# A change to a kernel

A Trainium2 kernel in raw Bass. Each change is traced through the code before it is run; then its result is given, and at the end why.

## The inputs

From the reference program:

~~~python
D_MODEL = 1024
BATCH = 1
SEQ = 256
DEPTH = 2
N_EVEN = (DEPTH + 1) // 2
N_ODD = DEPTH // 2
A_QK_DIM = 64
A_V_DIM = 2 * A_QK_DIM
A_WIDTH = D_MODEL // 2
A_HEADS = A_WIDTH // A_V_DIM
ROPE_DIM = A_QK_DIM // 4
ROPE_THETA = 500000.0
Q_BLOCK = 128
B_WIDTH = D_MODEL // 2
B_HEADS = 8
B_HEAD_DIM = B_WIDTH // B_HEADS
CONV_WIDTH = 4
LRU_C = 8.0
IN_WIDTH = 3 * A_WIDTH + 2 * B_WIDTH
POOL_WINDOWS = (2, 4, 8, 16)
POOL_GROUPS = len(POOL_WINDOWS)
POOL_GROUP_DIM = D_MODEL // POOL_GROUPS
FFN_DIM = 2816
N_EXPERTS = 8
TOP_K = 2
EXPERT_DIM = 3584
NORM_EPS = 1e-6
SUBLN_EPS = 1e-5
DEPTH_2 = 1
GRID_W = 64
CTX_LEN = 256
CHUNK = 64
F_TINY = 1e-30
DN_HEADS = 4
DN_DK = 128
DN_DV = 128
DN_QK = DN_HEADS * DN_DK
DN_V = DN_HEADS * DN_DV
CONV_K = 3
HG_HEADS = 4
HG_DK = 128
HG_DV = 128
HG_K = HG_HEADS * HG_DK
HG_V = HG_HEADS * HG_DV
N_GROUPS = 4
EXPERTS_PER_GROUP = 8
N_EXPERTS_2 = N_GROUPS * EXPERTS_PER_GROUP
TOP_K_IN_GROUP = 2
D_EXPERT = D_MODEL // 2
MOE_BLOCK = 128
def setup_inputs(seed=0):
    out = dict(first_inputs(seed))
    for name, value in second_inputs(seed + 1).items():
        if name != "x":
            out[name + "_2"] = value
    return out
def setup_inputs(seed=0):
    import zlib
    import numpy as np
    out = dict(_drawn_inputs(seed))
    spreads = {}
    factors = {'rg_ba': 8.0,
     'rg_bx': 8.0,
     'ctx_2': 4.888,
     'c_ctx_2': 8.0,
     'b_ada_2': 3.017,
     'g_mix_2': 8.0,
     'g_ffn_2': 5.401,
     'g_final_2': 7.408,
     'dn_norm_g_2': 8.0,
     'hg_norm_g_2': 8.0,
     'b_router_grp_2': 8.0,
     'b_router_exp_2': 35.772}
    for name, (base, spread) in spreads.items():
        noise = np.random.default_rng([zlib.crc32(name.encode()), seed]).standard_normal(out[name].shape)
        drawn = base * np.exp(spread * noise) if base else spread * noise
        out[name] = jnp.asarray(drawn.astype(out[name].dtype))
    for name, factor in factors.items():
        out[name] = (out[name] * factor).astype(out[name].dtype)
    return out
~~~

## The kernel

This version passes the check below. Parts that the changes do not touch are left out, as marked.

~~~python
import math
from contextlib import ExitStack
import numpy as np
import concourse.bass as bass
from concourse import mybir
F32 = mybir.dt.float32
ALU = mybir.AluOpType
ACT = mybir.ActivationFunctionType
AX = mybir.AxisListType
P = 128
D = 1024
KC = D // P
S = 256
NT = S // P
H = 4
EPS = 1e-6
# ... lines 17 to 20 left out
UW = 512
# ... lines 22 to 27 left out
C_ID, C_ONE, C_LE, C_GE, C_IOTA = 0, 128, 256, 384, 512
# ... lines 29 to 37 left out
    at, out = 0, {}
# ... lines 39 to 42 left out
OFF_A, NA = row_offsets(ROWS_A)
OFF_B, NB = row_offsets(ROWS_B)
# ... lines 45 to 52 stand in the diff
        ("Sg_sum", 1), ("attX_sum", 1), ("og_sum", 1), ("f_proj", 1), ("hz_proj", 1), ("gate_proj", 1),
        ("kdT_ready", 1), ("Sg_sum", 1), ("attX_sum", 1), ("og_sum", 1), ("o_ss", 1), ("gate_proj", 3), ("br", 8),
        ("grow_sum", 1), ("y2_ready", 2), ("grow_sum", 1), ("logits_ready", 1), ("rank2_sum", 1)],
    "ve_mixer1": [("eps_ready", 1), ("cols_ready", 1), ("lam_dot", 1), ("nl_ready", 1), ("qk_copied", 4),
# ... lines 57 to 63 stand in the diff
        ("qF_ready", 1)],
    "ve_hgrn2": [("y_gated", 1), ("lb_shift", 1), ("kk_ready", 1), ("f_parts", 1), ("gg_ready", 1), ("kd_ready", 1),
        ("hv_ready", 1), ("qe_ready", 1), ("Sg_ready", 1), ("attX_ready", 1), ("og_ready", 1), ("kk_ready", 1),
# ... lines 67 to 73 stand in the diff
        ("kTok_ready", 1), ("q_sq", 1), ("q_rs", 1)],
# ... lines 75 to 79 left out
def constants():
# ... lines 81 to 104 left out
    band = np.zeros((S, 4, S), np.float32)
# ... lines 106 to 110 left out
def build(nc, ins, out):
    ctx = ExitStack()
    with ctx:
# ... lines 114 to 128 left out
        def inc(name):
            if name not in shared:
                return sem(name)
            k = emitted[name] = emitted.get(name, 0) + 1
            group, value = place[name, k]
            emitted[group] = emitted.get(group, 0) + 1
            assert emitted[group] == value, (name, k)
            return sem(group)
        def at(name, value):
            if name not in shared:
                return sem(name), value
            group, total = place[name, value]
            return sem(group), total
        def sb(name, shape):
            return ctx.enter_context(nc.sbuf_tensor(name, shape, F32))
        ring = sb("ring", [P, NSLOT, SLOT])
        res = sb("res", [P, NT, D])
# ... lines 146 to 155 left out
        ps = ctx.enter_context(nc.psum_tensor("ps", [P, 8, 512], F32))
# ... lines 157 to 180 left out
        def bank(b, *dims):
            v = ps[:, b, :]
            if len(dims) == 2:
                v = ps[:, b, 0:dims[0] * dims[1]].rearrange("p (a b) -> p a b", a=dims[0])
            return v
        ident = table[:, C_ID:C_ID + P]
# ... lines 187 to 193 left out
        def colA(name, i=0, n=1):
            o = OFF_A[name][0] + i
            return pA[:, o:o + n]
# ... lines 197 to 199 left out
        def over(ap, n):
            shape = list(ap.shape)
            return ap[..., None].to_broadcast(shape + [n])
        def rep(ap, m):
            return ap[:, None, :].to_broadcast([P, m, ap.shape[-1]])
        xn = area(0, NT, D)
# ... lines 206 to 229 left out
        hTx = hT[:, :, 0:S]
# ... lines 231 to 233 left out
        poolT = area(5120, KC, S)
# ... lines 235 to 249 left out
        facc = area(7168, NT, D)
        ss, ms, lnv, rstd = sm(NT), sm(NT), sm(NT), sm(NT)
        lamv = area(16924, 4, 64)
        lams = sm(8)
# ... lines 254 to 267 left out
        mod = sm(48, 2)
        scT = [v[:, :].rearrange("p (k c) -> p k c", c=32) for v in (rowsA, rowsB)]
        gA, gC, gM = sm(KC), sm(KC), sm(KC)
# ... lines 271 to 277 left out
        hTc = hT[:, :, S:2 * S]
        cres = facc
        fgrow = area(15360, D)
# ... lines 281 to 324 left out
        frow = area(16384, D)
        dg2 = area(17408, KC, P)
        glrow = area(10240, D)
# ... lines 328 to 341 left out
        plan = [("win%d" % i, *cols("w_in_even", 512 * i), done)
                for i, done in enumerate((("qk_proj", 2), ("qk_proj", 4), ("v_proj", 1), ("xb_proj", 1), ("gb_proj", 1)))]
        plan += [("ada%d" % i, *cols("w_ada_2", 512 * i), ("ada", i // 4 + 1)) for i in range(12)]
        plan += [("wout%d" % i, *cols("w_out_even", 512 * i), ("y_ready", i + 1)) for i in range(2)]
        FU = [(u * UW, min(UW, FFN - u * UW)) for u in range(-(-FFN // UW))]
        for u, (f0, n) in enumerate(FU):
            seen = (f0 + n) // P
# ... lines 349 to 356 stand in the diff
        U1 = F1 // UW
        UNITS = E1 * U1
        number = {e[0]: i for i, e in enumerate(plan)}
        COL = {"k": 512, "v": 1024, "q": 0, "zd": 1536, "hq": 2064, "f0": 2576, "hi": 3600, "f1": 3088, "hz": 4112,
               "gd0": 4624, "gd1": 5136, "gh0": 5648, "gh1": 6160}
        READ = {"k": ("S_ready", 8), "v": ("S_ready", 8), "q": ("S_ready", 8), "zd": ("zd_proj", 1), "hq": ("hq_proj", 1),
                "hi": ("hi_proj", 1), "f0": ("f_proj", 1), "f1": ("f_proj", 2), "hz": ("hz_proj", 1),
                "gd0": ("gate_proj", 1), "gd1": ("gate_proj", 2), "gh0": ("gate_proj", 3), "gh1": ("gate_proj", 4)}
# ... lines 365 to 394 left out
        def _(sp):
            def load(i, before):
                _, src, k, n, _ = entry(i)
# ... lines 398 to 403 left out
            def stream_units(x, R, first):
                def fetch(t, e, w, j):
                    s_ = 3 * (w % 2) + t
                    name, k = (("moe_wg", KC), ("moe_wu", KC), ("moe_wd", 4))[t]
                    src = ins[name][0][e, :, j * UW:(j + 1) * UW] if t < 2 else ins[name][0][e, j * UW:(j + 1) * UW, :]
# ... lines 409 to 448 left out
            def stream_pairs(x, R, first):
                def load_pair(p, need):
                    for part, w in enumerate([ins[n][0] for n in ("w_exp_gate_2", "w_exp_up_2", "w_exp_down_2")]):
                        if part == 0 and need is not None:
                            sp.wait_ge(*at("m2_g", need))
                        if part == 1 and need is not None:
                            sp.wait_ge(*at("m2_u", need))
                        if part == 2 and need is not None:
                            sp.wait_ge(*at("m2_dn", need))
                        for j in range(2):
                            s_ = 3 * j + part
                            if first[s_] and need is None:
                                sp.wait_ge(*at(first[s_][0], first[s_][1]))
                            dst = ring[:, s_, :].rearrange("p (k n) -> p k n", k=KC if part < 2 else 4)
# ... lines 463 to 468 left out
            def overflow_pairs():
                sp.wait_ge(*at("rounds2_ready", 1))
                rounds = sp.value_load(rounds_i[1][0:1, 0:1], min_val=1, max_val=8)
                with sp.If(rounds > 1):
                    sp.wait_ge(*at("m2_dn", PAIRS))
                    with sp.Fori(1, rounds) as r:
                        stream_pairs("x", r * PAIRS, [None] * NSLOT)
                        sp.wait_ge(*at("m2_dn", r * PAIRS + PAIRS))
                        sp.sem_inc(sem("rounds_streamed"), 1)
            before = [None] * NSLOT
            for i in range(len(plan)):
                if i == 1:
                    sp.wait_ge(*at("rows_in", 16 * (len(ROWS_A) + len(ROWS_B))))
                    sp.wait_ge(*at("x_in", 16))
                    sp.wait_ge(*at("table_in", 16))
                load(i, before[i % NSLOT])
                before[i % NSLOT] = plan[i][4]
# ... lines 486 to 488 left out
            for i in range(P2, M2):
                load(i, before[i % NSLOT])
# ... lines 491 to 499 stand in the diff
            def take(name):
                i = number[name]
                _, src, k, n, _ = entry(i)
# ... lines 503 to 522 left out
            def ada_cols(g):
# ... lines 524 to 526 left out
                for m in range(4):
                    last = nc.tensor.transpose(ps[:, (7, 4, 7)[g], m * P:(m + 1) * P], modrow[:, g % 2, m * P:(m + 1) * P], ident)
# ... lines 529 to 534 stand in the diff
                                                   xn[:, t, c * P:(c + 1) * P], ident)
                    if c % 2:
                        last.then_inc(inc("xnT_ready"), 1)
# ... lines 538 to 544 left out
            def units_round(x, R):
# ... lines 546 to 570 left out
                def expert(e, b, n0, h0):
                    x_ = xgT[:, b, 0:KC * C1].rearrange("p (k c) -> p k c", k=KC)
# ... lines 573 to 619 left out
            def pairs_round(x, R):
# ... lines 621 to 645 left out
                def pair(p, b):
                    x_ = xgT[:, b, :].rearrange("p (k c) -> p k c", k=KC)
# ... lines 648 to 690 left out
            def routed_units():
# ... lines 692 to 695 left out
                chain(ps[:, 7, 2 * E:3 * E], [(ones, seli[:, 0, 0:E]), (ones, seli[:, 1, 0:E])]).then_inc(inc("rank1_sum"), 1)
# ... lines 697 to 704 left out
            norm_T(0)
            pe.wait_ge(*at("rows_in", 16 * (len(ROWS_A) + len(ROWS_B))))
# ... lines 707 to 712 stand in the diff
                for m in range(4):
                    last = chain(ps[:, b + m // 2, (m % 2) * S:(m % 2 + 1) * S],
                                 [(w[:, k, m * P:(m + 1) * P], hTx[:, k, :]) for k in range(KC)])
# ... lines 716 to 737 left out
            for qt in range(NT):
# ... lines 739 to 758 left out
                last.then_inc(inc("wT_ready"), 1)
# ... lines 760 to 763 left out
                last.then_inc(inc("o_ready"), 1)
# ... lines 765 to 770 left out
                last.then_inc(inc("oT_ready"), 1)
# ... lines 772 to 778 left out
            last.then_inc(inc("gates_ready"), 1)
            ada_cols(2)
            pe.wait_ge(*at("mod_part", 3))
            for part in range(2):
                if part:
                    pe.wait_ge(*at("rec_ready", 1))
                for n in range(2):
# ... lines 786 to 790 left out
                    if part:
# ... lines 792 to 797 stand in the diff
                    u, j = chunks[n]
                    if j == 0:
                        g_, u_ = take("fg%d" % u), take("fu%d" % u)
                    last = mlp_up(g_, u_, j, n, S, hTx)
                if n >= 1:
# ... lines 803 to 805 left out
                    for t in range(NT):
                        for c in range(2):
                            last = mm(ps[:, 4 + 2 * t + c, :], actb[:, (n - 1) % 4, t * P:(t + 1) * P],
# ... lines 809 to 830 stand in the diff
            last.then_inc(inc("logits_ready"), 1)
            routed_units()
            w = take("k")
# ... lines 834 to 841 stand in the diff
            w = take("v")
# ... lines 843 to 941 left out
            def value(s_, d):
# ... lines 943 to 1099 left out
            pe.wait_ge(*at("dg_ready", 1))
# ... lines 1101 to 1105 left out
            for n in range(2):
                w = take("wo%d" % n)
                for t in range(NT):
                    last = chain(ps[:, 4 + 2 * n + t, :], [(mg[:, k, t * P:(t + 1) * P], w[:, k, :]) for k in range(KC)])
# ... lines 1110 to 1120 stand in the diff
            last.then_inc(inc("logits_ready"), 1)
            routed_pairs()
        @block.vector
        def _(ve):
            V = nc.vector
            def done(ins_, name="ve_step"):
                count[name] = count.get(name, 0) + 1
                ins_.then_inc(inc(name), 1)
                ve.wait_ge(*at(name, count[name]))
            def norm(i, src=res):
# ... lines 1131 to 1148 stand in the diff
                nT[0] += 1
                done(last, name)
            def top(E, lg_, m, oh):
                done(V.tensor_reduce(m, lg_, AX.X, ALU.max))
                done(V.tensor_tensor(oh, lg_, over(m, E), ALU.is_equal))
# ... lines 1154 to 1320 left out
            for qt in range(NT):
# ... lines 1322 to 1341 left out
                ve.wait_ge(*at("o_ready", qt + 1))
# ... lines 1343 to 1349 left out
                ve.wait_ge(*at("oT_ready", qt + 1))
# ... lines 1351 to 1359 left out
            done(V.tensor_tensor(gt, gt, gbF, ALU.mult), "gelu_in")
            ve.wait_ge(*at("rg_sig", 1))
            done(V.tensor_tensor(rg_r, rg_r, over(nl3, S), ALU.mult), "log_a")
# ... lines 1363 to 1366 left out
            done(V.tensor_scalar(rg_u, rg_u, -1.0, 0.0, ALU.mult, ALU.max), "one_minus")
# ... lines 1368 to 1374 left out
            done(V.scalar_tensor_tensor(mixT[:, 4:8, :], rg_h, 0.5, gel, ALU.mult, ALU.mult), "rec_ready")
            for n in range(2):
                ve.wait_ge(*at("y_ready", n + 1))
# ... lines 1378 to 1383 stand in the diff
            NFC = FFN // P
# ... lines 1385 to 1390 left out
            for t in range(NT):
# ... lines 1392 to 1414 stand in the diff
            norm_modulate(hTc, gC, mod[:, 0:8, 1], "hTc_ready")
            norm(4)
            norm_copy(2, colA("ln_ffn_odd", 0, 8))
            ve.wait_ge(*at("logits_ready", 1))
            done(V.tensor_copy(lgt[:, :, 0:E1], ps[:, 6, 0:NT * E1].rearrange("p (t e) -> p t e", t=NT)))
            route(1, E1, C1, lgt[:, :, 0:E1], None)
            gain = colA("ln_ffn_odd", 0, 8)
            def copy1(x_):
                C = C1
                for b in range(2):
                    last = V.tensor_tensor(x_[:, 4 * b:4 * b + 4, :], bank(5 + b, 4, C), over(gain[:, 4 * b:4 * b + 4], C), ALU.mult)
# ... lines 1426 to 1436 stand in the diff
            done(V.memset(xraw[:, :, :, S + 1:S + 2], 0.0))
            def conv(dst, c0, n):
                for m in range(4):
                    last = V.tensor_scalar(dst(m), xraw[:, m, 0:n, 0:S], colB("dn_conv_2", c0 + m), None, ALU.mult)
# ... lines 1441 to 1526 left out
            def value(s_, d):
# ... lines 1528 to 1649 left out
            for c in range(4):
                ve.wait_ge(*at("br", c + 1))
                gate = gd0[:, 2 * c:2 * c + 2, :] if c < 2 else sgt[:, 2 * c:2 * c + 2, :]
                done(V.tensor_tensor(mg[:, 2 * c:2 * c + 2, :], bank(4 + c, 2, S), gate, ALU.mult), "br_read")
            for c in range(4):
# ... lines 1655 to 1660 stand in the diff
                for t in range(NT):
                    done(V.tensor_tensor(sgt[:, 2 * (2 * n + t):2 * (2 * n + t) + 2, :], bank(4 + 2 * n + t, 2, S),
# ... lines 1663 to 1672 stand in the diff
            done(V.tensor_tensor(lg36, ps[:, 6, 0:NT * 36].rearrange("p (t e) -> p t e", t=NT), rep(brt, NT), ALU.add))
# ... lines 1674 to 1676 left out
            done(V.tensor_tensor(gdf, grp, over(gmx, 4), ALU.subtract), "grp_shift")
# ... lines 1678 to 1687 left out
            def copy2(x_):
                C = P
                for b in range(2):
                    for k in range(4):
                        c = 4 * b + k
                        last = V.tensor_scalar(x_[:, c, :], ps[:, 2 + b, k * C:(k + 1) * C], gM[:, c:c + 1],
# ... lines 1694 to 1706 stand in the diff
                return nc.scalar.activation(*a, **k)
            def done(ins_, name="ac_step"):
# ... lines 1709 to 1723 stand in the diff
                ac.wait_ge(*at("rounds%d_ready" % i, 1))
            def units_round(x, R):
                G_ = E1 + 1
                def turned(g, b):
# ... lines 1728 to 1730 left out
                    act(un_GcT[:, b, 4:6, :], ps[:, 5:7, 4 * C1:512], ACT.Copy).then_inc(inc("m1_gcT"), 1)
                gate = flat[:, 0:3 * S].rearrange("p (r m n) -> p r m n", r=3, m=2)[:, :, 0, :]
                turned(0, 0)
                with ac.Fori(0, E1 // 2) as p:
                    for b in range(2):
# ... lines 1736 to 1745 left out
                        act(ysb[:, 0:3 * S], flat[:, 3 * 512:3 * 512 + 3 * S], ACT.Copy).then_inc(inc("m1_y"), 1)
# ... lines 1747 to 1752 left out
            def pairs_round(x, R):
                G_ = PAIRS + 1
                def turned(g, b):
                    ac.wait_ge(*at("m2_gath", R * G_ + g + 1))
                    act(GcT[:, b, :, :], ps[:, 7, 0:NT * P].rearrange("p (t q) -> p t q", t=NT), ACT.Copy).then_inc(inc("m2_gcT"), 1)
                turned(0, 0)
                with ac.Fori(0, PAIRS // 2) as q:
                    for b in range(2):
# ... lines 1761 to 1765 left out
                        act(pr_actT, ps[:, 0, :].rearrange("p (c q) -> p c q", c=4), ACT.Copy).then_inc(inc("m2_aT"), 1)
                        turned(p + 1, 1 - b)
                        ac.wait_ge(*at("m2_dn", n))
                        act(ysb.rearrange("p (c n) -> p c n", c=2), ps[:, 4:6, :], ACT.Copy).then_inc(inc("m2_y"), 1)
# ... lines 1770 to 1775 left out
            ac.dma_start(rowsA[OFF_A["ln_mix_even"][0]:8, :], ins["ln_mix_even"][0].rearrange("(r d) -> r d", d=P)).then_inc(inc("rows_in"), 16)
# ... lines 1777 to 1782 left out
            for name, n in ROWS_B:
                o = OFF_B[name][0]
                v = ins[name] if name == "c_ctx_2" else ins[name][0]
# ... lines 1786 to 1793 stand in the diff
            done(act(nl2, nl, ACT.Exp, scale=-1.0))
            done(act(nl2, nl2, ACT.Ln, bias=1.0), "nl_ln")
# ... lines 1796 to 1799 left out
            done(last, "c_silu")
# ... lines 1801 to 1806 stand in the diff
                    if i >= 2:
                        ac.wait_ge(*at("ada_cols", i - 1))
                    act(modrow[:, i % 2, :], ps[:, 5 + i % 2, :], ACT.Copy).then_inc(inc("mod_row"), 1)
            ac.wait_ge(*at("hT_ready", 1))
            for qt in range(NT):
                nk = P * (qt + 1)
                ac.wait_ge(*at("s_shifted", qt + 1))
                done(act(sc[:, :, 0:nk], sc[:, :, 0:nk], ACT.Exp, scale=0.125), "s_exp")
                mod_rows(qt, qt + 1)
                ac.wait_ge(*at("o_ms", qt + 1))
                done(act(o4c, o4b, ACT.Ln))
# ... lines 1818 to 1823 stand in the diff
            for m in range(4):
# ... lines 1825 to 1850 stand in the diff
            ac.wait_ge(*at("vc_conv", 1))
            done(act(vc, vc, ACT.Silu), "vc_ready")
            ac.wait_ge(*at("qc_conv", 1))
            done(act(qc, qc, ACT.Silu))
# ... lines 1855 to 1860 stand in the diff
            done(act(spa, spa, ACT.Ln, bias=1.0), "sp_ln")
            ac.wait_ge(*at("k_ss", 1))
            done(act(sq, ps[:, 0:4, :], ACT.Ln, bias=epsc))
            done(act(sq, sq, ACT.Exp, scale=-0.5), "k_rs")
# ... lines 1865 to 1885 left out
            def turned(s_, d):
                ac.wait_ge(*at("At_ready", 2 * s_ + d + 1))
                act(WK[s_ % 2][d][1], banks(s_, d)[1], ACT.Copy).then_inc(inc("At_copied"), 1)
            def product(s_, d, l):
                g = s_ % 2
                ac.wait_ge(*at("P%d_ready" % g, level_count(s_, d, l)))
                act(WK[g][d][6], banks(s_, d)[0], ACT.Copy).then_inc(inc("P%d_copied" % g), 1)
            def key(s_, d):
                ac.wait_ge(*at("wT_dn", 2 * s_ + d + 1))
                act(WK[s_ % 2][d][2], banks(s_, d)[0], ACT.Copy, scale=-1.0).then_inc(inc("nw_ready"), 1)
# ... lines 1896 to 1907 left out
            ac.wait_ge(*at("S_ready", 8))
# ... lines 1909 to 1914 stand in the diff
            ac.wait_ge(*at("lb_shift", 1))
# ... lines 1916 to 1921 left out
            for d in range(2):
# ... lines 1923 to 1925 left out
                for h in range(H):
                    for dst, sign in ((ff, 1.0), (kk, -1.0)):
# ... lines 1928 to 1933 stand in the diff
                ac.wait_ge(*at("gg_ready", d + 1))
                end = 2 * S - 1 if d == 0 else S
                for h in range(H):
                    last = act(Wd[:, h, :], ggc[:, h, :], ACT.Exp, scale=-1.0, bias=ggc[:, h, end - S:end - S + 1])
                done(last, "kd_exp")
                done(act(eg, ggx, ACT.Exp), "eg_exp")
                if d == 1:
                    ac.wait_ge(*at("hz_proj", 1))
                    for h in range(H):
                        last = act(zh[:, h, :].rearrange("p (c r) -> p c r", r=4), permuted(ps[:, 4 + h // 2, (h % 2) * S:(h % 2 + 1) * S]), ACT.Silu)
# ... lines 1944 to 1949 stand in the diff
                    ac.wait_ge(*at("Wd_ready", 8 * d + l + 1))
                    w_ = W2[l % 2].rearrange("p h (n s b) -> p (h n) s b", s=2, b=1 << l)
                    act(w_[:, :, 1 - d, :], w_[:, :, 1 - d, :], ACT.Exp)
                    act(w_[:, :, d, :], w_[:, :, d, :], ACT.Exp, scale=-1.0).then_inc(inc("W_exp"), 1)
            ac.wait_ge(*at("og_ready", 2))
            done(act(rs, og, ACT.Square), "o_sq")
# ... lines 1956 to 1961 stand in the diff
                done(act(sgt[:, 4 * i:4 * i + 4, :], ps[:, 2 * (i % 2):2 * (i % 2) + 2, :].rearrange("p b (h q) -> p (b h) q", h=2),
# ... lines 1963 to 1977 stand in the diff
            po.dma_start(res[:, :, :], ins["x"][0].rearrange("(t p) d -> p t d", p=P)).then_inc(inc("x_in"), 16)
            po.dma_start(table[:, :], ins["k_table"]).then_inc(inc("table_in"), 16)
            po.dma_start(const1, ins["k_table1"]).then_inc(inc("table1_in"), 16)
# ... lines 1981 to 1986 stand in the diff
                for h in range(8):
                    o = 64 * (h % 2)
                    po.dma_start(wgate[o:o + 64, g, h // 2, o:o + 64], ins[name][0, h]).then_inc(inc("wgate_in"), 16)
            po.wait_ge(*at("act_ready", 1))
            po.dma_start(cres, ins["ctx_2"][0].rearrange("(t p) d -> p t d", p=P)).then_inc(inc("ctx_in"), 16)
            po.dma_start(rw1, ins["router_w"][0].rearrange("(k p) e -> p k e", p=P)).then_inc(inc("router1_in"), 16)
            po.dma_start(brow, ins["pool_scale"].to_broadcast([P, D])).then_inc(inc("pool_scale_in"), 16)
            po.dma_start(fgrow, ins["final_g"][None, :].to_broadcast([P, D])).then_inc(inc("fgrow_in"), 16)
            po.dma_start(wba[:, :, :], ins["w_in_2"][0, :, 2048:2064].rearrange("(k p) n -> p k n", p=P)).then_inc(inc("wba_in"), 16)
            po.dma_start(alog, ins["dn_a_log_2"][0].rearrange("a b -> (a b)")[None, :].to_broadcast([P, 8])).then_inc(inc("dt_in"), 16)
            po.dma_start(dtb, ins["dn_dt_bias_2"][0].rearrange("a b -> (a b)")[None, :].to_broadcast([P, 8])).then_inc(inc("dt_in"), 16)
            po.wait_ge(*at("bg_ready", 1))
            po.wait_ge(*at("vTok_ready", 1))
            po.wait_ge(*at("kTok_ready", 1))
            po.wait_ge(*at("qF_ready", 1))
            def offs(s_, d, l):
                g = s_ % 2
                if l <= 2:
                    po.wait_ge(*at("At_copied", 2 * s_ + d + 1))
                else:
                    po.wait_ge(*at("P%d_ready" % g, level_count(s_, d, l - 2)))
                G.tensor_tensor(WK[g][d][2 + l % 2], WK[g][d][1], rep(level_mask(l, d == 0), 4), ALU.mult)\
                    .then_inc(inc("Aoff%d_ready" % g), 1)
            def key_decayed(s_, d):
                g, t = s_ % 2, TILE[d][s_]
                po.wait_ge(*at("T%d_ready" % g, t_count(s_, d, 0)))
                G.tensor_tensor(WK[g][d][0], kTok[:, t, :, :], over(bg[:, t, 4 * d:4 * d + 4], P), ALU.mult)
            def key_to_end(s_, d):
                g, t = s_ % 2, TILE[d][s_]
                po.wait_ge(*at("Aoff%d_ready" % g, level_count(s_, d, 6)))
                po.wait_ge(*at("eR", 2 * s_ + d + 1))
# ... lines 2018 to 2020 left out
            def value_scaled(s_, d):
                g, t = s_ % 2, TILE[d][s_]
                po.wait_ge(*at("P%d_ready" % g, level_count(s_, d, 5)))
# ... lines 2024 to 2045 left out
            for d in range(2):
                for l in range(8):
# ... lines 2048 to 2054 left out
                    g_ = ggx.rearrange("p h (n c) -> p (h n) c", c=2 * b)
# ... lines 2056 to 2072 left out
def kernel(**inputs):
# ... lines 2074 to 2076 left out
    arrays, ins = {}, {}
    given = {name: inputs[name] for name in NAMES}
    given.update(constants())
    for name, a in given.items():
        a = np.ascontiguousarray(a)
        arrays["in_" + name] = a
        ins[name] = nc.dram_tensor("in_" + name, a.shape, mybir.dt.from_np(a.dtype), kind="ExternalInput").ap()
# ... lines 2084 to 2087 left out
~~~

## The check

Each version is built for the chip and then run in the instruction-level simulator with its race detector on. The run must end, and the outputs must be finite and agree with the reference within bounds. A version can fail by a data race, a semaphore race, a deadlock, NaN or inf, wrong values, a read of memory that it has not written, or a refusal by the build. The simulator fills memory that was never written with NaN and refuses most reads of bytes that still belong to an earlier tile.

## Change 1, to the kernel above

~~~diff
--- before.py
+++ after.py
@@ -45,8 +45,8 @@
 SHARED = {
     "pe_mixer1": [("colsT_ready", 1), ("qk_proj", 4), ("v_proj", 1), ("xb_proj", 1), ("gb_proj", 1),
         ("rot_ready", 1), ("scores_ready", 1), ("wT_ready", 1), ("o_ready", 1), ("oT_ready", 1), ("scores_ready", 1),
-        ("wT_ready", 1), ("o_ready", 1), ("oT_ready", 1), ("gates_ready", 1), ("y_ready", 2), ("pool_ready", 1),
-        ("pool_y", 1), ("logits_ready", 1), ("rank1_sum", 1)],
+        ("wT_ready", 1), ("o_ready", 1), ("oT_ready", 1), ("gates_ready", 1), ("y_ready", 2), ("pool_ready", 4),
+        ("pool_y", 4), ("logits_ready", 1), ("rank1_sum", 1)],
     "pe_deltanet": [("k_proj", 4), ("v2_proj", 4), ("q_proj", 1), ("ba_proj", 1), ("k_ss", 1), ("gcs_sum", 1),
         ("kT_ready", 1), ("vT_ready", 1), ("q_ss", 1)],
     "pe_hgrn2": [("zd_proj", 1), ("o_ss", 1), ("hq_proj", 1), ("f_proj", 1), ("hi_proj", 1), ("kdT_ready", 1),
@@ -57,7 +57,7 @@
         ("v_copied", 1), ("xb_copied", 1), ("xc_ready", 1), ("rope_done", 1), ("s_shifted", 1), ("w_ready", 1),
         ("wT_copied", 1), ("o_copied", 1), ("o_ms", 1), ("o_normed", 1), ("o_copied", 1), ("s_shifted", 1),
         ("w_ready", 1), ("wT_copied", 1), ("o_copied", 1), ("o_ms", 1), ("o_normed", 1), ("o_copied", 1),
-        ("gelu_in", 1), ("log_a", 1), ("one_minus", 1), ("rec_ready", 1), ("poolT_copied", 1),
+        ("gelu_in", 1), ("log_a", 1), ("one_minus", 1), ("rec_ready", 1), ("poolT_copied", 4),
         ("hTc_ready", 1), ("sel1_ready", 1), ("top1_diff", 1), ("rounds1_ready", 1)],
     "ve_deltanet": [("kraw", 1), ("kc_conv", 1), ("vraw", 1), ("vc_conv", 1), ("qraw", 1), ("qc_conv", 1),
         ("g_pre", 1), ("gdec_ready", 1), ("gcs_ready", 1), ("bg_ready", 1), ("kF_ready", 1), ("vTok_ready", 1),
@@ -67,7 +67,7 @@
         ("f_parts", 1), ("gg_ready", 1), ("kd_ready", 1), ("qe_ready", 1), ("Sg_ready", 1), ("attX_ready", 1),
         ("og_ready", 1), ("y_gated", 1), ("dg_ready", 1), ("br_read", 4), ("mg_ready", 1), ("dg_ready", 1),
         ("grp_shift", 1), ("sel2_ready", 1), ("top2_diff", 1), ("rounds2_ready", 1)],
-    "ve_end": [("result", 1)],
+    "ve_end": [("result", 2)],
     "ac_mixer1": [("lam_exp", 1), ("nl_ln", 1), ("c_silu", 1), ("gb_copied", 1), ("s_exp", 1), ("o_rstd", 1),
         ("s_exp", 1), ("o_rstd", 1), ("gelu_tanh", 1), ("rg_sig", 1), ("rg_exp", 1), ("rg_sqrt", 1), ("top1_exp", 1)],
     "ac_deltanet": [("k_sq", 1), ("vc_ready", 1), ("ba_read", 1), ("sp_ln", 1), ("k_rs", 1), ("egc_ready", 1),
@@ -349,8 +349,8 @@
             plan += [("fg%d" % u, *cols("ffn_wg", f0, n), ("gu_ready", seen)),
                      ("fu%d" % u, *cols("ffn_wu", f0, n), ("gu_ready", seen)),
                      ("fd%d" % u, *rows("ffn_wd", f0, n // P), ("down_done", seen))]
-        plan += [("band", ins["k_band"].rearrange("(k p) g t -> p k (g t)", p=P), NT, 4 * S, ("pool_ready", 1))]
-        plan += [("poolw", ins["pool_w"][0].rearrange("g (k p) n -> p (g k) n", p=P), 8, S, ("pool_y", 1))]
+        plan += [("band", ins["k_band"].rearrange("(k p) g t -> p k (g t)", p=P), NT, 4 * S, ("pool_ready", 4))]
+        plan += [("poolw", ins["pool_w"][0].rearrange("g (k p) n -> p (g k) n", p=P), 8, S, ("pool_y", 4))]
         while len(plan) % NSLOT:
             plan.append(("pad%d" % len(plan), None, 0, 0, ("down_done", 1)))
         M1 = len(plan)
@@ -491,9 +491,10 @@
                 before[i % NSLOT] = entry(i)[4]
             stream_pairs("m", 0, before)
             overflow_pairs()
-            sp.wait_ge(*at("result", 1))
-            sp.dma_start(out[0].rearrange("(t p) d -> p t d", p=P), res[:, :, :]).then_inc(inc("out_stored"), 16)
-            sp.wait_ge(*at("out_stored", 16))
+            for t in range(NT):
+                sp.wait_ge(*at("result", t + 1))
+                sp.dma_start(out[0, t * P:(t + 1) * P, :], res[:, t, :]).then_inc(inc("out_stored"), 16)
+            sp.wait_ge(*at("out_stored", 16 * NT))
         @block.tensor
         def _(pe):
             mm = nc.tensor.matmul
@@ -529,6 +530,7 @@
                 last.then_inc(inc("ada_cols"), 1)
             def norm_T(i, x_at=None):
                 pe.wait_ge(*at("xn_ready", (i if x_at is None else x_at) + 1))
+                pe.wait_ge(*at("xn_act", (i if x_at is None else x_at) + 1))
                 for c in range(KC):
                     for t in range(NT):
                         last = nc.tensor.transpose(ps[:, c // 2, (c % 2) * S + t * P:(c % 2) * S + (t + 1) * P],
@@ -707,6 +709,7 @@
             nc.tensor.transpose(ps[:, 7, 0:NA], rowsA[0:NA, :], ident[0:NA, 0:NA])
             nc.tensor.transpose(ps[:, 7, 128:128 + NB], rowsB[0:NB, :], ident[0:NB, 0:NB]).then_inc(inc("colsT_ready"), 1)
             pe.wait_ge(*at("hT_ready", 1))
+            pe.wait_ge(*at("hT_act", 1))
             pe.wait_ge(*at("cols_ready", 1))
             for b, name in ((4, "win0"), (0, "win1")):
                 w = take(name)
@@ -792,6 +795,7 @@
                         last.then_inc(inc("y_ready"), 1)
             norm_T(1)
             pe.wait_ge(*at("hT_ready", 2))
+            pe.wait_ge(*at("hT_act", 2))
             chunks = [(u, j) for u, (f0, n) in enumerate(FU) for j in range(n // P)]
             for n in range(len(chunks) + 1):
                 if n < len(chunks):
@@ -809,22 +813,26 @@
                                       d_[:, j, c * 512:(c + 1) * 512], start=(n == 1), stop=(n == len(chunks)))
                     last.then_inc(inc("down_done"), 1)
             pe.wait_ge(*at("xn_ready", 3))
+            pe.wait_ge(*at("xn_act", 3))
             w = take("band")
             for c in range(KC):
                 last = chain(ps[:, c // 2, (c % 2) * S:(c % 2 + 1) * S],
                              [(xn[:, t, c * P:(c + 1) * P], w[:, t, (c // 2) * S:(c // 2 + 1) * S]) for t in range(NT)])
-            last.then_inc(inc("pool_ready"), 1)
-            pe.wait_ge(*at("poolT_copied", 1))
+                if c % 2:
+                    last.then_inc(inc("pool_ready"), 1)
             w = take("poolw")
-            for t in range(NT):
-                for g in range(4):
+            for g in range(4):
+                pe.wait_ge(*at("poolT_copied", g + 1))
+                for t in range(NT):
                     last = chain(ps[:, 4 + 2 * t + g // 2, (g % 2) * S:(g % 2 + 1) * S],
                                  [(poolT[:, 2 * g + k, t * P:(t + 1) * P], w[:, 2 * g + k, :]) for k in range(2)])
-            last.then_inc(inc("pool_y"), 1)
+                last.then_inc(inc("pool_y"), 1)
             norm_T(2, 3)
             pe.wait_ge(*at("hTc_ready", 1))
+            pe.wait_ge(*at("hTc_act", 1))
             norm_T(3, 4)
             pe.wait_ge(*at("hT_ready", 3))
+            pe.wait_ge(*at("hT_act", 3))
             pe.wait_ge(*at("router1_in", 16))
             for t in range(NT):
                 last = chain(ps[:, 6, t * E1:(t + 1) * E1], [(hTx[:, k, t * P:(t + 1) * P], rw1[:, k, :]) for k in range(KC)])
@@ -834,8 +842,9 @@
             pe.wait_ge(*at("res_ready", 4))
             for m in range(4):
                 chain(ps[:, 4 + m, S:2 * S], [(w[:, k, m * P:(m + 1) * P], hT[:, k, S:2 * S]) for k in range(KC)])
-            norm_T(4, 6)
+            norm_T(4, 5)
             pe.wait_ge(*at("hT_ready", 4))
+            pe.wait_ge(*at("hT_act", 4))
             for m in range(4):
                 chain(ps[:, 4 + m, 0:S], [(w[:, k, m * P:(m + 1) * P], hTx[:, k, :]) for k in range(KC)])\
                     .then_inc(inc("k_proj"), 1)
@@ -1110,11 +1119,12 @@
                 last.then_inc(inc("y2_ready"), 1)
             pe.wait_ge(*at("grow_ready", 1))
             pe.wait_ge(*at("dg_ready", 2))
-            norm_T(5, 7)
+            norm_T(5, 6)
             for i in range(2):
                 last = mm(ps[:, 4 + i, :], ones, dg2[:, 4 * i:4 * i + 4, :], start=True, stop=True)
             last.then_inc(inc("grow_sum"), 1)
             pe.wait_ge(*at("hT_ready", 5))
+            pe.wait_ge(*at("hT_act", 5))
             pe.wait_ge(*at("router2_in", 64))
             for t in range(NT):
                 last = chain(ps[:, 6, t * 36:(t + 1) * 36], [(hTx[:, k, t * P:(t + 1) * P], wre[:, k, :]) for k in range(KC)])
@@ -1131,18 +1141,22 @@
                 ve.wait_ge(*at("sumsq", i + 1))
                 done(V.tensor_scalar(ms, ss, 1.0 / D, EPS, ALU.mult, ALU.add), "ms_ready")
                 ve.wait_ge(*at("rstd_ready", i + 1))
+                done(V.tensor_scalar(xn[:, 0, :], src[:, 0, :], rstd[:, 0:1], None, ALU.mult), "xn_ready")
+            def norm_result(i, row, names):
+                ve.wait_ge(*at("sumsq", i + 1))
+                done(V.tensor_scalar(ms, ss, 1.0 / D, EPS, ALU.mult, ALU.add), "ms_ready")
+                ve.wait_ge(*at("rstd_ready", i + 1))
                 for t in range(NT):
-                    last = V.tensor_scalar(xn[:, t, :], src[:, t, :], rstd[:, t:t + 1], None, ALU.mult)
-                done(last, "xn_ready")
+                    done(V.scalar_tensor_tensor(res[:, t, :], res[:, t, :], rstd[:, t:t + 1], row, ALU.mult, ALU.mult), names[t])
             def norm_copy(i, gain):
-                for b in range(4):
+                for b in (0, 2):
                     ve.wait_ge(*at("xnT_ready", 4 * nT[0] + b + 1))
                     last = V.tensor_tensor(hTx[:, 2 * b:2 * b + 2, :], bank(b, 2, S), over(gain[:, 2 * b:2 * b + 2], S), ALU.mult)
                 nT[0] += 1
                 done(last, "hT_ready")
             nT = [0]
             def norm_modulate(dst, gain, shift, name):
-                for c in range(KC):
+                for c in (0, 1, 4, 5):
                     ve.wait_ge(*at("xnT_ready", 4 * nT[0] + c // 2 + 1))
                     last = V.tensor_scalar(dst[:, c, :], ps[:, c // 2, (c % 2) * S:(c % 2 + 1) * S], gain[:, c:c + 1],
                                            shift[:, c:c + 1], ALU.mult, ALU.add)
@@ -1378,6 +1392,8 @@
                 for t in range(NT):
                     last = V.tensor_tensor(res[:, t, n * 512:(n + 1) * 512], res[:, t, n * 512:(n + 1) * 512],
                                            ps[:, 4 + 2 * n + t, :], ALU.add)
+                    if n and t == 0:
+                        last.then_inc(inc("res_half"), 1)
             done(last, "res_ready")
             norm(1)
             norm_copy(1, colA("ln_ffn_even", 0, 8))
@@ -1392,23 +1408,25 @@
                 for c in range(2):
                     last = V.tensor_tensor(res[:, t, c * 512:(c + 1) * 512], res[:, t, c * 512:(c + 1) * 512],
                                            ps[:, 4 + 2 * t + c, :], ALU.add)
+                if t == 0:
+                    last.then_inc(inc("res_half"), 1)
             done(last, "res_ready")
             norm(2)
-            ve.wait_ge(*at("pool_ready", 1))
             for b in range(4):
-                last = V.tensor_tensor(poolT[:, 2 * b:2 * b + 2, :], bank(b, 2, S),
-                                       over(colA("ln_mix_odd", 2 * b, 2), S), ALU.mult)
-            done(last, "poolT_copied")
+                ve.wait_ge(*at("pool_ready", b + 1))
+                V.tensor_tensor(poolT[:, 2 * b:2 * b + 2, :], bank(b, 2, S),
+                                over(colA("ln_mix_odd", 2 * b, 2), S), ALU.mult).then_inc(inc("poolT_copied"), 1)
             ve.wait_ge(*at("pool_scale_in", 16))
-            ve.wait_ge(*at("pool_y", 1))
-            for t in range(NT):
-                for c in range(2):
+            for c in range(2):
+                ve.wait_ge(*at("pool_y", 2 * c + 2))
+                for t in range(NT):
                     last = V.tensor_tensor(ps[:, 4 + 2 * t + c, :], ps[:, 4 + 2 * t + c, :], brow[:, c * 512:(c + 1) * 512], ALU.mult)
-            done(last)
-            for t in range(NT):
-                for c in range(2):
+                done(last)
+                for t in range(NT):
                     last = V.tensor_tensor(res[:, t, c * 512:(c + 1) * 512], res[:, t, c * 512:(c + 1) * 512],
                                            ps[:, 4 + 2 * t + c, :], ALU.add)
+                    if c and t == 0:
+                        last.then_inc(inc("res_half"), 1)
             done(last, "res_ready")
             ve.wait_ge(*at("ctx_in", 16))
             norm(3, cres)
@@ -1426,11 +1444,8 @@
                 return last
             routed_units(copy1)
             done(V.memset(lams[:, 7:8], 0.0), "res_ready")
-            norm(5)
             ve.wait_ge(*at("fgrow_in", 16))
-            for t in range(NT):
-                last = V.tensor_tensor(res[:, t, :], xn[:, t, :], fgrow, ALU.mult)
-            done(last, "res_ready")
+            norm_result(5, fgrow, ("res_half", "res_ready"))
             norm(6)
             norm_modulate(hTx, gA, mod[:, 0:8, 0], "hT_ready")
             V.memset(xraw[:, :, :, 0:1], 0.0)
@@ -1655,6 +1670,9 @@
                 ve.wait_ge(*at("br", 4 + c + 1))
                 done(V.tensor_tensor(mtmp, bank(4 + c, 2, S), sgt[:, 8 + 2 * c:10 + 2 * c, :], ALU.mult))
                 done(V.tensor_tensor(mg[:, 2 * c:2 * c + 2, :], mg[:, 2 * c:2 * c + 2, :], mtmp, ALU.add), "mg_ready" if c == 3 else "ve_step")
+            for c in range(8):
+                last = V.tensor_scalar(dg2[:, c, :], ident, mod[:, 40 + c, 0:1], None, ALU.mult)
+            done(last, "dg_ready")
             ve.wait_ge(*at("grow_ready", 1))
             for n in range(2):
                 ve.wait_ge(*at("y2_ready", n + 1))
@@ -1663,10 +1681,9 @@
                                          grow[:, n * 512:(n + 1) * 512].rearrange("p (a b) -> p a b", a=2), ALU.mult))
                     last = V.tensor_tensor(res[:, t, n * 512:(n + 1) * 512], res[:, t, n * 512:(n + 1) * 512],
                                            sgt[:, 2 * (2 * n + t):2 * (2 * n + t) + 2, :].rearrange("p a b -> p (a b)"), ALU.add)
-            for c in range(8):
-                last2 = V.tensor_scalar(dg2[:, c, :], ident, mod[:, 40 + c, 0:1], None, ALU.mult)
-            done(last2, "dg_ready")
-            done(V.memset(lams[:, 7:8], 0.0), "res_ready")
+                    if n and t == 0:
+                        last.then_inc(inc("res_half"), 1)
+            done(last, "res_ready")
             norm(7)
             norm_modulate(hTx, gM, mod[:, 24:32, 0], "hT_ready")
             ve.wait_ge(*at("logits_ready", 2))
@@ -1694,13 +1711,11 @@
                                                mod[:, 24 + c, 0:1], ALU.mult, ALU.add)
                 return last
             routed_pairs(copy2)
-            done(V.tensor_tensor(facc, facc, frow[:, None, :].to_broadcast([P, NT, D]), ALU.mult))
-            done(V.tensor_tensor(res[:, :, :], res[:, :, :], facc, ALU.add), "res_ready")
-            norm(8)
+            for t in range(NT):
+                done(V.tensor_tensor(facc[:, t, :], facc[:, t, :], frow, ALU.mult))
+                done(V.tensor_tensor(res[:, t, :], res[:, t, :], facc[:, t, :], ALU.add), ("res_half", "res_ready")[t])
             ve.wait_ge(*at("glrow_in", 16))
-            for t in range(NT):
-                last = V.tensor_tensor(res[:, t, :], xn[:, t, :], glrow, ALU.mult)
-            done(last, "result")
+            norm_result(8, glrow, ("result", "result"))
         @block.scalar
         def _(ac):
             def act(*a, **k):
@@ -1709,15 +1724,31 @@
                 count[name] = count.get(name, 0) + 1
                 ins_.then_inc(inc(name), 1)
                 ac.wait_ge(*at(name, count[name]))
-            def norm(i, src=res, need=None):
-                name, value = need or ("res_ready", i)
-                ac.wait_ge(*at(name, value))
+            def functions(names):
+                nc.scalar.preload_act_table_set(names)
+            LN_EXP, SIG_TANH = "natural_log_exp_and_others", "sigmoid_and_others"
+            def norm(i, src, needs, scaled=True):
                 for t in range(NT):
+                    ac.wait_ge(*at(*needs[t]))
                     last = act(xn[:, t, :], src[:, t, :], ACT.Square, accum_out=ss[:, t:t + 1])
                 done(last, "sumsq")
                 ac.wait_ge(*at("ms_ready", i + 1))
                 done(act(lnv, ms, ACT.Ln))
                 done(act(rstd, lnv, ACT.Exp, scale=-0.5), "rstd_ready")
+                if scaled:
+                    act(xn[:, 1, :], src[:, 1, :], ACT.Copy, scale=rstd[:, 1:2]).then_inc(inc("xn_act"), 1)
+            nT = [0]
+            def gained(dst, gain, name, shift=None):
+                for b in (1, 3):
+                    ac.wait_ge(*at("xnT_ready", 4 * nT[0] + b + 1))
+                    for c in (2 * b, 2 * b + 1):
+                        x_, g_ = ps[:, b, (c % 2) * S:(c % 2 + 1) * S], gain[:, c:c + 1]
+                        if shift is None:
+                            last = act(dst[:, c, :], x_, ACT.Copy, scale=g_)
+                        else:
+                            last = act(dst[:, c, :], x_, ACT.Identity, scale=g_, bias=shift[:, c:c + 1])
+                nT[0] += 1
+                last.then_inc(inc(name), 1)
             def route(i):
                 ac.wait_ge(*at("top%d_diff" % i, 1))
                 done(act(e2_, dm, ACT.Exp), "top%d_exp" % i)
@@ -1786,8 +1817,10 @@
                 if len(v.shape) == 2:
                     v = v.rearrange("a b -> (a b)")
                 ac.dma_start(rowsB[o:o + n, :], v.rearrange("(r d) -> r d", d=P)).then_inc(inc("rows_in"), 16)
-            norm(0, res, ("x_in", 16))
+            functions(LN_EXP)
+            norm(0, res, [("x_in", 16)] * 2)
             ac.wait_ge(*at("cols_ready", 1))
+            gained(hTx, colA("ln_mix_even", 0, 8), "hT_act")
             ac.wait_ge(*at("lam_dot", 1))
             done(act(lams[:, 2:4], lams[:, 0:2], ACT.Exp), "lam_exp")
             done(act(nl, colA("rg_lam", 0, 4), ACT.Abs))
@@ -1801,6 +1834,7 @@
             ac.wait_ge(*at("gb_proj", 1))
             act(gbF[:, 0:2, :], bank(4, 2, S), ACT.Copy)
             done(act(gbF[:, 2:4, :], bank(5, 2, S), ACT.Copy), "gb_copied")
+            functions(LN_EXP)
             def mod_rows(i0, i1):
                 for i in range(i0, i1):
                     ac.wait_ge(*at("ada", i + 1))
@@ -1818,6 +1852,7 @@
                 done(act(o4c, o4c, ACT.Exp, scale=-0.5), "o_rstd")
                 if qt:
                     mod_rows(2, 3)
+            functions(SIG_TANH)
             ac.wait_ge(*at("gelu_in", 1))
             done(act(gel, gt, ACT.Tanh, scale=0.7978845608028654), "gelu_tanh")
             ac.wait_ge(*at("gates_ready", 1))
@@ -1825,26 +1860,38 @@
                 act(rg_r[:, m, :], ps[:, m // 2, (m % 2) * S:(m % 2 + 1) * S], ACT.Sigmoid, bias=colA("rg_ba", m))
                 last = act(rg_i[:, m, :], ps[:, 2 + m // 2, (m % 2) * S:(m % 2 + 1) * S], ACT.Sigmoid, bias=colA("rg_bx", m))
             done(last, "rg_sig")
+            functions("exp_and_others")
             ac.wait_ge(*at("log_a", 1))
             done(act(rg_a, rg_r, ACT.Exp))
             done(act(rg_r, rg_r, ACT.Tanh), "rg_exp")
+            functions("sqrt_and_others")
             ac.wait_ge(*at("one_minus", 1))
             done(act(rg_u, rg_u, ACT.Sqrt), "rg_sqrt")
-            norm(1)
+            functions(LN_EXP)
+            norm(1, res, [("res_half", 1), ("res_ready", 1)])
+            gained(hTx, colA("ln_ffn_even", 0, 8), "hT_act")
+            functions("silu_and_others")
             for n in range(FFN // P):
                 ac.wait_ge(*at("gu_ready", n + 1))
                 if n >= 4:
                     ac.wait_ge(*at("act_ready", n - 3))
                 act(sgb[:, n % 4, :], ps[:, n % 4, 0:256], ACT.Silu).then_inc(inc("sg_ready"), 1)
-            norm(2)
+            functions(LN_EXP)
+            norm(2, res, [("res_half", 2), ("res_ready", 2)])
             ac.wait_ge(*at("ctx_in", 16))
-            norm(3, cres, ("poolT_copied", 1))
+            norm(3, cres, [("poolT_copied", 4)] * 2)
+            gained(hTc, gC, "hTc_act", mod[:, 0:8, 1])
             ac.wait_ge(*at("hTc_ready", 1))
-            norm(4, res, ("res_ready", 3))
+            norm(4, res, [("res_half", 3), ("res_ready", 3)])
+            gained(hTx, colA("ln_ffn_odd", 0, 8), "hT_act")
             route(1)
+            functions("silu_and_others")
             routed_units()
-            norm(5, res, ("res_ready", 4))
-            norm(6, res, ("res_ready", 5))
+            functions(LN_EXP)
+            norm(5, res, [("res_ready", 4)] * 2, False)
+            norm(6, res, [("res_half", 4), ("res_ready", 5)])
+            gained(hTx, gA, "hT_act", mod[:, 0:8, 0])
+            functions("silu_and_others")
             ac.wait_ge(*at("kc_conv", 1))
             done(act(kc, kc, ACT.Silu))
             done(act(sq, kc, ACT.Square), "k_sq")
@@ -1855,6 +1902,7 @@
             ba = ps[:, 6, 0:64].rearrange("p (t n) -> p t n", t=4)
             ac.wait_ge(*at("g_pre", 1))
             done(act(beta, ba[:, :, 0:8], ACT.Sigmoid), "ba_read")
+            functions(LN_EXP)
             done(act(alog, alog, ACT.Exp))
             done(act(spa, gdec, ACT.Abs))
             done(act(spa, spa, ACT.Exp, scale=-1.0))
@@ -1909,6 +1957,7 @@
             done(act(rs, oF, ACT.Square), "o_sq")
             ac.wait_ge(*at("zd_proj", 1))
             done(act(zs, ps[:, 0:2, :].rearrange("p b (h q) -> p (b h) q", h=2), ACT.Silu), "z_silu")
+            functions(LN_EXP)
             ac.wait_ge(*at("o_ss", 1))
             done(act(rs, ps[:, 2:4, :].rearrange("p b (h q) -> p (b h) q", h=2), ACT.Ln, scale=1.0 / P, bias=epsc))
             done(act(rs, rs, ACT.Exp, scale=-0.5), "rs_done")
@@ -1928,6 +1977,7 @@
                         act(dst[:, h, 0:S].rearrange("p (c r) -> p c r", r=4), permuted(ps[:, 4 + h, 0:S]), ACT.Sigmoid, scale=sign)
                         last = act(dst[:, h, S:2 * S], ps[:, 4 + h, S:2 * S], ACT.Sigmoid, scale=sign)
                 done(last, "f_sig")
+                functions(LN_EXP)
                 ac.wait_ge(*at("f_parts", d + 1))
                 act(f2, f2, ACT.Ln)
                 done(act(ff, ff, ACT.Ln), "f_ln")
@@ -1944,6 +1994,7 @@
                     done(last, "z_silu")
                     ac.wait_ge(*at("gate_proj", 1))
                     done(act(gd0, ps[:, 6:8, :].rearrange("p b (h q) -> p (b h) q", h=2), ACT.Sigmoid), "gate_sig")
+                    functions(LN_EXP)
                 ac.wait_ge(*at("kdT_ready", d + 1))
                 done(act(kdTok, ps[:, 0:2, :].rearrange("p t (h q) -> p t h q", h=H), ACT.Copy), "kdTok_ready")
                 for l in range(8):
@@ -1956,6 +2007,7 @@
             ac.wait_ge(*at("o_ss", 2))
             done(act(rs, ps[:, 6:8, :].rearrange("p b (h q) -> p (b h) q", h=2), ACT.Ln, scale=1.0 / P, bias=epsc))
             done(act(rs, rs, ACT.Exp, scale=-0.5), "rs_done")
+            functions(SIG_TANH)
             ac.wait_ge(*at("y_gated", 2))
             for i in range(1, 4):
                 ac.wait_ge(*at("gate_proj", i + 1))
@@ -1963,15 +2015,19 @@
                          ACT.Sigmoid), "gate_sig")
             ac.wait_ge(*at("grow_sum", 1))
             done(act(grow.rearrange("p (a b) -> p a b", a=2), ps[:, 0:2, :], ACT.Copy), "grow_ready")
-            norm(7, res, ("res_ready", 6))
+            functions(LN_EXP)
+            norm(7, res, [("res_half", 5), ("res_ready", 6)])
+            gained(hTx, gM, "hT_act", mod[:, 24:32, 0])
             ac.wait_ge(*at("grow_sum", 2))
             done(act(frow.rearrange("p (a b) -> p a b", a=2), ps[:, 4:6, :], ACT.Copy), "frow_ready")
             gdf = oh2[:, :, 0:4]
             ac.wait_ge(*at("grp_shift", 1))
             done(act(gdf, gdf, ACT.Exp), "grp_exp")
             route(2)
+            functions("silu_and_others")
             routed_pairs()
-            norm(8, res, ("res_ready", 7))
+            functions(LN_EXP)
+            norm(8, res, [("res_half", 6), ("res_ready", 7)], False)
         @block.gpsimd
         def _(po):
             G = nc.gpsimd
@@ -1981,6 +2037,7 @@
             for i, name in enumerate(("lam_q1", "lam_q2", "lam_k1", "lam_k2")):
                 po.dma_start(lamv[:, i, :], ins[name].to_broadcast([P, 64])).then_inc(inc("lam_in"), 16)
             po.wait_ge(*at("hT_ready", 1))
+            po.wait_ge(*at("hT_act", 1))
             G.memset(wgate, 0.0).then_inc(inc("wgate_zero"), 1)
             po.wait_ge(*at("wgate_zero", 1))
             for g, name in enumerate(("rg_wa", "rg_wx")):
~~~

### Trace

1. Hunks in order.
- `SHARED`: `pool_ready`, `pool_y` and `poolT_copied` go from 1 to 4, `result` to 2.
- Ring plan: `band` and `poolw` are released at counts 4.
- SP: the output is stored in two row-tile DMAs.
- PE: waits on `xn_act`, `hT_act` and `hTc_act`; pool loops reordered (banks 0-3, then 4-7); `norm_T` indices 6→5 and 7→6.
- VE: `norm` scales row 0 only; new `norm_result`; `norm_copy` takes banks 0 and 2; `norm_modulate` takes c = 0, 1, 4, 5; `res_half` increments added; `dg2` written earlier; the tail is per row.
- ACT: `functions`, per-row waits, scaling of row 1, `gained` on banks 1 and 3.
- GpSimd: a wait on `hT_act` before the `wgate` memset.

2. Shared counters. `inc` asserts emission order within a group. PE emits `y_ready` twice, then `pool_ready` at c = 1, 3, 5, 7 (four), then `pool_y` once per g (four), then `logits_ready`. That equals the list. VE emits `rec_ready`, four `poolT_copied`, `hTc_ready`. It emits `mg_ready`, then `dg_ready`, then `grp_shift`, also as listed. `result` is emitted twice. The assertion holds.

3. `xn_ready` numbering. `norm` runs for 0, 1, 2, 3, 4, 6, 7, giving counts 1 to 7; 5 and 8 now use `norm_result`. PE waits 1, 2, 3 (pool), 4 from `norm_T(2, 3)`, 5 from `norm_T(3, 4)`, 6 from `norm_T(4, 5)`, 7 from `norm_T(5, 6)`. ACT emits `xn_act` for the same seven, since 5 and 8 pass `False`. `sumsq`, `ms_ready` and `rstd_ready` still run to 9. The counts match.

4. Split of the gain. PE makes six `norm_T` calls, 24 increments of `xnT_ready`. ACT calls `gained` for norms 0, 1, 3, 4, 6, 7, so its `nT` is 0 to 5, like VE's. First call: VE waits 1 and 3, ACT waits 2 and 4. Last: VE 21 and 23, ACT 22 and 24. Each waits for the bank it reads, and PE is then in another bank, so the bank × quadrant rule of the Trainium skill's PSUM page holds. PE refills these banks only after both `hT_ready` and `hT_act` (or the `hTc` pair). `hT_act` reaches 1 to 5 and PE waits 1 to 5.

5. Operands of `gained`. Does ACT read gains before they exist? The first call follows `cols_ready`. For `hTc`, `xnT_ready` 10 needs `xn_ready` 4, from VE's `norm(3, cres)`. VE's own `norm_modulate(hTc, gC, ...)` follows that norm directly, so `gC` and `mod` precede it. The computation of `gA` and `gM` is left out. `Copy` with a `[P,1]` scale and `Identity` with scale and bias fit the ScalarE page's operand forms; reads and writes are fp32.

6. `res_half`. Increments: mixer 1 (n = 1, t = 0) → 1; FFN → 2; pool (c = 1, t = 0) → 3; `norm_result(5)` → 4; mixer 2 → 5; final row 0 → 6. ACT waits 1, 2, 3, 4, 5, 6 for norms 1, 2, 4, 6, 7, 8. Each follows the last write to row 0. In the pool loop c = 0 ended with its addition earlier on the same queue.

7. Is `done(..., "res_half")` a real wait? `count` has not seen the direct `then_inc` calls. It waits for 1 when the value is already 3, and in the tail for 2 when it is at least 5. The wait is empty. What follows it is row 1: `res[:, 1, :]`, and in the tail `facc[:, 1, :]`, disjoint from row 0. Then `done(..., "res_ready")` waits at its true count (5, later 7), after the row 0 instruction on the strict FIFO. No read of row 0 relies on the empty wait, and the increments all come from one engine in order.

8. `xn` reuse. Square writes both rows, `sumsq` orders VE's row 0 scaling after it, and `done(..., "rstd_ready")` precedes ACT's row 1 scaling. The pool chain reads both rows after counts 3. Norm 3 overwrites `xn` after `poolT_copied` 4, hence after `pool_ready` 4. Norm 4 follows ACT's own wait for `xnT_ready` 12. Norms 5 and 8 write squares only, and `norm_result` reads `res`. VE overwrites `res` in place after `sumsq`, so ACT's reads have ended. With `res_half` 6, VE still uses `facc` (7168 to 9216) and `frow` (16384 on), clear of `xn` (0 to 2048).

9. Pool. VE's copy of bank b waits `pool_ready` b+1 while PE writes later banks. `poolT` is at 5120 to 7168, clear of `xn`. PE's g waits `poolT_copied` g+1. For c = 0 VE waits `pool_y` 2, when banks 4 and 6 are complete; PE then writes 5 and 7. For c = 1 VE waits 4. The product is followed by `done(last)` before the addition. Ring slots are released after their last reads. Closed.

10. VE now leaves `hT_ready` with `xnT_ready` known only to the third of four. Who relied on the fourth? GpSimd gains `hT_act` 1. After norm 6, VE issues `V.memset(xraw[:, :, :, 0:1], 0.0)` at once, possibly while PE still transposes c = 6 and 7 out of `xn`. This is a race only if `xraw` overlaps `xn`; its area is left out, so nothing printed establishes a fault.

11. Earlier starts. `dg2` (17408 to 18432) is written before `grow_ready` and `y2_ready`, while PE may read `mg` or the first diagonal. Those areas are left out. `fgrow` and `frow` end at or below 17408. With `res_half` 5, ACT writes `xn` row 0 while VE uses `sgt[:, 6:8, :]` and `grow`; both places are left out. PE waits `dg_ready` 2 before reading `dg2`, and VE issued it before the residual sums, so no cycle arises.

12. Output. SP waits `result` 1, stores row tile 0, waits 2, stores tile 1, then waits 32. Two DMAs share `out_stored`, which the DMA page warns about for intermediate values; only the full 32 is waited for. VE writes row 1 while row 0 is stored, disjoint bytes.

13. Table sets. `functions` names sets such as `natural_log_exp_and_others`. The ScalarE page says the back end places a load before each activation that needs one, so a poorly chosen set should cost time. The Trainium skill does not describe `preload_act_table_set`. Four new semaphores are created; the existing total is left out.

14. Deadlock at the start. ACT's `gained` needs `cols_ready`, which needs PE's `colsT_ready`, emitted before PE waits for `hT_act` 1. ACT needs `xnT_ready` 2 and 4 from `norm_T(0)`, emitted earlier still. No cycle.

15. Weighing. No printed line gives a certain fault. What remains are unseen placements, such as those of `xraw`, `mg` and `sgt`, which could give a race, and the preload call. The riskiest new access is ACT's read of banks 1 and 3 beside VE and PE; it is closed by `ac.wait_ge(*at("xnT_ready", 4 * nT[0] + b + 1))` together with PE's `hT_act` waits. The forecast is a pass.

Verdict before the run: it passes the check (chance of passing: 73 in 100).

### Result

The version passed the check.

## Why change 1 passed

A near version failed with a data race:

~~~text
RaceCondition: Single-core race (core 0)
WRITE(ring) without proper synchronization with prior op READ(ring) which is PE instruction #829, but this WRITE is only synchronized with PE instructions through #826. The current op is SDMA packets on HWDGE queue of SP (qSPDynamicHW) engines 0,1,2,3,4,5,6,7,8,9,10,11,12,13,14,15 (#40 on engine 0).
Prior Instruction I-2136 :  PE Matmult out=[dt.float32@ps_set+768:[[4096, 128], [1, 256]]] in=[dt.float32@ring_set+4352:[[24576, 128], [1, 256]], dt.float32@arena_set+384:[[18700, 128], [1, 128]]] start_tensor_calc=True stop_tensor_calc=False tile_size=(128, 128) tile_position=(0, 0) 
[cut]
~~~

From that version to this one:

~~~diff
--- before.py
+++ after.py
@@ -350,5 +350,5 @@
                      ("fu%d" % u, *cols("ffn_wu", f0, n), ("gu_ready", seen)),
                      ("fd%d" % u, *rows("ffn_wd", f0, n // P), ("down_done", seen))]
-        plan += [("band", ins["k_band"].rearrange("(k p) g t -> p k (g t)", p=P), NT, 4 * S, ("pool_ready", 1))]
+        plan += [("band", ins["k_band"].rearrange("(k p) g t -> p k (g t)", p=P), NT, 4 * S, ("pool_ready", 4))]
         plan += [("poolw", ins["pool_w"][0].rearrange("g (k p) n -> p (g k) n", p=P), 8, S, ("pool_y", 4))]
         while len(plan) % NSLOT:
@@ -843,5 +843,5 @@
             for m in range(4):
                 chain(ps[:, 4 + m, S:2 * S], [(w[:, k, m * P:(m + 1) * P], hT[:, k, S:2 * S]) for k in range(KC)])
-            norm_T(4, 6)
+            norm_T(4, 5)
             pe.wait_ge(*at("hT_ready", 4))
             pe.wait_ge(*at("hT_act", 4))
@@ -1120,5 +1120,5 @@
             pe.wait_ge(*at("grow_ready", 1))
             pe.wait_ge(*at("dg_ready", 2))
-            norm_T(5, 7)
+            norm_T(5, 6)
             for i in range(2):
                 last = mm(ps[:, 4 + i, :], ones, dg2[:, 4 * i:4 * i + 4, :], start=True, stop=True)
~~~

The place where the near version broke is the ring slot of `band`. `pool_ready` is now incremented at c = 1, 3, 5 and 7, and every c reads `w[:, t, (c // 2) * S:...]`. The plan entry `("pool_ready", 4)` makes SP's next load into that slot wait for the increment on the last matmul.

The near version kept `("pool_ready", 1)`, a count that meant the whole loop when the increment stood after it. Its message fits that line. The other two differing lines, `norm_T(4, 6)` and `norm_T(5, 7)`, change only the counts awaited on `xn_ready` and `xn_act`. Those waits would ask for 7 and 8 where `norm` has given 6 and 7, a separate fault that the message does not report. The unsynchronised read is a PE Matmult with output at ps+768, which is 512 + 256: bank 1, upper half, so c = 3. Its operands fit too: arena+384 is 3 × 128 in `xn` row 0, and ring+4352 is 4096 + 256, the second group of `band` in slot 1. The write is known ordered only through PE #826. Counting two matmuls per c, #829 is the first of c = 3, so #826 is the last of c = 1, where the first increment sits.

The rule comes from the message and the code: a refill must be ordered after the slot's last read. In the kernel before the change, the single increment after the loop gave that order at count 1. On a chip nothing in the printed code would hold the DMA back either, so it could overwrite `band` while PE still reads it; this was not run.

The trace in hindsight. The forecast was right. Step 9 decided the matter with "Ring slots are released after their last reads", which is true, but it showed neither the `band` entry nor the matmul carrying the fourth increment; step 2 had counted the four. Steps 10 and 11 left `xraw`, `mg` and `sgt` open as unprinted areas, and step 13 left the preload call and the semaphore total open. The pass settles these for the build and the simulator's race detector, not for a chip. Step 15 named the bank reads in `gained` as the riskiest access, while the near version's run points to the ring release.

To carry over. When one completion increment is split into several inside a loop, recheck every wait on that name, including buffer-release entries in a load plan: a release must name the count that follows the last read of the slot.
